# A change to a kernel

A Trainium2 kernel in Tile. Each change is traced through the code before it is run; then its result is given, and at the end why.

## The inputs

From the reference program:

~~~python
D_MODEL = 1024
BATCH = 1
SEQ = 2048
DEPTH = 1
GRID_W = 64
CTX_LEN = 256
N_MIXERS = 2
N_A_LAYERS = (DEPTH + N_MIXERS - 1) // N_MIXERS
N_B_LAYERS = DEPTH // N_MIXERS
EPS = 1e-6
HG_EXPAND = 128
HG_HEADS = D_MODEL // HG_EXPAND
HG_DK = HG_EXPAND
HG_DV = D_MODEL // HG_HEADS
HG_F = HG_HEADS * HG_DK
CHUNK = 64
D_RNN = D_MODEL
LRU_BLOCKS = 4
LRU_BW = D_RNN // LRU_BLOCKS
LRU_CONV_W = 4
LRU_C = 8.0
D_FF = 2816
FFN_CONV_W = 3
kernel_name = "hybrid_hgrn2_rglru_convffn_prefix_dit"
_drawn_inputs = setup_inputs
def setup_inputs(seed: int = 0) -> dict:
    key = jax.random.key(seed)
    ks = iter(jax.random.split(key, 32))
    nrm = lambda shape, s: jax.random.normal(next(ks), shape, jnp.float32) * s
    D = D_MODEL
    a0 = jax.random.uniform(next(ks), (N_B_LAYERS, 2, D_RNN), jnp.float32, 0.9, 0.999)
    sig = a0 ** (1.0 / LRU_C)
    lam = jnp.log(sig) - jnp.log1p(-sig)
    return {
        "x": nrm((BATCH, SEQ, D), 1.0),
        "c": nrm((BATCH, D), 1.0),
        "ctx": nrm((BATCH, CTX_LEN, D), 1.0),
        "c_ctx": nrm((D,), 1.0),
        "w_ada": nrm((DEPTH, D, 6 * D), D ** -0.5),
        "b_ada": nrm((DEPTH, 6 * D), 0.02),
        "norm_g": 1.0 + nrm((DEPTH, 2, D), 0.02),
        "hg_w_in": nrm((N_A_LAYERS, D, 5 * D), D ** -0.5),
        "hg_lb_logits": nrm((N_A_LAYERS + 1, 2, HG_F), 0.1),
        "hg_gnorm": 1.0 + nrm((N_A_LAYERS, HG_DV), 0.02),
        "hg_w_out": nrm((N_A_LAYERS, D, D), D ** -0.5),
        "lru_w_in": nrm((N_B_LAYERS, D, 2 * D_RNN), D ** -0.5),
        "lru_conv_w": nrm((N_B_LAYERS, LRU_CONV_W, D_RNN), LRU_CONV_W ** -0.5),
        "lru_conv_b": nrm((N_B_LAYERS, D_RNN), 0.02),
        "lru_wa": nrm((N_B_LAYERS, 2, LRU_BLOCKS, LRU_BW, LRU_BW), LRU_BW ** -0.5),
        "lru_ba": nrm((N_B_LAYERS, 2, D_RNN), 0.02),
        "lru_wx": nrm((N_B_LAYERS, 2, LRU_BLOCKS, LRU_BW, LRU_BW), LRU_BW ** -0.5),
        "lru_bx": nrm((N_B_LAYERS, 2, D_RNN), 0.02),
        "lru_lambda": lam,
        "lru_w_out": nrm((N_B_LAYERS, D_RNN, D), D_RNN ** -0.5),
        "ffn_w_up": nrm((DEPTH, D, 2 * D_FF), D ** -0.5),
        "ffn_conv_w": nrm((DEPTH, FFN_CONV_W, 2 * D_FF), FFN_CONV_W ** -0.5),
        "ffn_conv_b": nrm((DEPTH, 2 * D_FF), 0.02),
        "ffn_w_down": nrm((DEPTH, D_FF, D), D_FF ** -0.5),
        "final_g": 1.0 + nrm((D,), 0.02),
    }
def setup_inputs(seed=0):
    import zlib
    import numpy as np
    out = dict(_drawn_inputs(seed))
    spreads = {}
    factors = {'ctx': 8.0,
     'c_ctx': 6.804,
     'norm_g': 3.368,
     'hg_lb_logits': 8.0,
     'hg_gnorm': 4.748,
     'ffn_conv_b': 5.261,
     'final_g': 2.82}
    for name, (base, spread) in spreads.items():
        noise = np.random.default_rng([zlib.crc32(name.encode()), seed]).standard_normal(out[name].shape)
        drawn = base * np.exp(spread * noise) if base else spread * noise
        out[name] = __import__('jax').numpy.asarray(drawn.astype(out[name].dtype))
    for name, factor in factors.items():
        out[name] = (out[name] * factor).astype(out[name].dtype)
    return out
~~~

## The kernel

This version passes the check below. Parts that the changes do not touch are left out, as marked.

~~~python
import heapq
import numpy as np
from contextlib import ExitStack, contextmanager
import concourse.bass as bass
import concourse.tile as tile
import concourse.bacc as bacc
from concourse import mybir
from concourse.bass_utils import run_bass_kernel_spmd
F32 = mybir.dt.float32
F32R = mybir.dt.float32r
BF16 = mybir.dt.bfloat16
U32 = mybir.dt.uint32
AF = mybir.ActivationFunctionType
OP = mybir.AluOpType
# ... lines 15 to 17 left out
D = 1024
T = 2048
TC = 256
NH = 8
KT = 8
# ... lines 23 to 29 left out
V_C, V_CC, V_NG, V_LB, V_GN, V_BA, V_N = 0, 8, 16, 32, 64, 65, 113
V_CW, V_CB = 0, 132
V_CN = 176
UT = 4
NS = 4 * UT
SEG = 33
def body(ctx, tc, a, out):
    nc = tc.nc
    pe, act, dve, pool, sp = nc.tensor, nc.scalar, nc.vector, nc.gpsimd, nc.sync
    cst = ctx.enter_context(tc.tile_pool(name="cst", bufs=1))
    dr = ctx.enter_context(tc.tile_pool(name="dr", bufs=1, space=DRAM))
    m_rows = [dr.tile([1, D], F32, name=f"m_row{i}") for i in range(4)]
    stash = [dr.tile([128, 4, NH, 128], F32, name=f"stash{i}") for i in range(NT)]
    wsc_d = [dr.tile([128, D], F32, name=f"wsc{k}") for k in range(KT)]
    lat_d = [dr.tile([128, D], F32, name=f"lat{i}") for i in range(NT)]
    vec = cst.tile([128, V_N], F32, name="vec")
    sp.dma_start(vec, a["vecs"])
# ... lines 47 to 54 left out
    def rms_scale(dst, ss, n, width):
        dve.tensor_scalar(dst, ss, 1.0 / width, EPS, OP.mult, OP.add)
        pool.tensor_tensor(dst, dst, mhalf[:, 0:n], OP.pow)
    def split(h, l, src):
        i = act.activation(h, src, AF.Copy)
        j = dve.tensor_tensor(l, src, h.bitcast(F32), OP.subtract)
        return i.ins, j.ins
    @contextmanager
    def behind_of(pair):
        with tc.issue_after(pair[0]), tc.issue_after(pair[1]):
            yield
# ... lines 66 to 75 left out
    def normalize(xt, junk, stp, on_act=False):
        ss = stp.tile([128, 1], F32, name="ss", tag="ss", bufs=2)
        rs = stp.tile([128, 1], F32, name="rs", tag="rs", bufs=2)
        act.activation(junk, xt, AF.Square, accum_out=ss)
        rms_scale(rs, ss, 1, D)
        if on_act:
            act.activation(xt, xt, AF.Copy, scale=rs)
        else:
            dve.tensor_scalar(xt, xt, rs, None, OP.mult)
    def transpose_mod(xt, hm, g, psp, A, B, tag, bufs, on_act):
        tp = psp.tile([128, 4, 128], F32, name="tp", tag=tag, bufs=bufs)
        for j in range(4):
            k = g * 4 + j
            pe.transpose(tp[:, j, :], xt[:, k * 128:(k + 1) * 128], ident)
        for j in range(4):
            k = g * 4 + j
            if on_act:
                act.activation(hm[:, k, :], tp[:, j, :], AF.Identity, bias=B[:, k:k + 1],
                               scale=A[:, k:k + 1])
            else:
                dve.tensor_scalar(hm[:, k, :], tp[:, j, :], A[:, k:k + 1], B[:, k:k + 1],
                                  OP.mult, OP.add)
# ... lines 98 to 107 left out
    gp = pool_(c1, "gp", 2)
# ... lines 109 to 119 left out
    def put_tok(hm, t, kh):
        b = lp.tile([128, 2, 4, 128], F32R, name="stg", tag="stg", bufs=1)
        split(b[:, 0], b[:, 1], hm[:, 4 * kh:4 * kh + 4])
# ... lines 123 to 126 left out
    def load_w(h, ty):
        raw = rawp.tile([128, D], F32, name="raw", tag="raw")
        sp.dma_start(raw, a["w_in"][h, ty])
        w = wp.tile([128, 2, KT, 128], F32R, name="w", tag="w")
        split(w[:, 0], w[:, 1], raw.rearrange("p (k n) -> p k n", k=KT))
        return w
    def new_hm():
        return xp.tile([128, KT, 128], F32, name="hm", tag="hm", bufs=1)
    def load_x(xt, t, hm):
        x_tile(xt, t)
        normalize(xt, hm.rearrange("p k n -> p (k n)"), gp, on_act=True)
    HEAD0 = (2, 1, 3, 0)
    staged = {}
    def stage(t):
        tag = ("ke", "ke", "qp", "qp", "qi", "qi", "xt", "hm", "stg", "raw")[t + 2]
        p = {"xt": xp, "hm": xp, "stg": lp, "raw": rawp}.get(tag, gp)
        staged[t] = p.tile([128, D], F32, name="x0", tag=tag, bufs=1 if p in (xp, lp) else 2)
        x_tile(staged[t], t)
    def turn_tok(tp, ts, ks):
        for i, k in enumerate(ks):
            for j, t in enumerate(ts):
                pe.transpose(tp[:, i, j], staged[t][:, k * 128:(k + 1) * 128], ident)
    def modulated(hm, tp, k, m, on_act):
        if on_act:
            return act.activation(hm, tp, AF.Identity, bias=B1[m][:, k:k + 1], scale=A1[m][:, k:k + 1])
        return dve.tensor_scalar(hm, tp, A1[m][:, k:k + 1], B1[m][:, k:k + 1], OP.mult, OP.add)
    with ExitStack() as c0:
        p0s = pool_(c0, "p0s", space=PSUM)
        silv = sil.rearrange("p (two k) -> p k two", two=2)
        silp = gp.tile([128, KT, 32], F32, name="silp", tag="kt", bufs=2)
        tps = [p0s.tile([128, 2, 2, 128], F32, name="tp", tag=f"tp{g}", bufs=1) for g in range(2)]
        mp = p0s.tile([128, 512], F32, name="mps")
        mt = p0s.tile([128, 4, 128], F32, name="mt")
        tps += [p0s.tile([128, 2, 2, 128], F32, name="tp", tag=f"tp{g}", bufs=1) for g in (2, 3)]
        ada = [place(i, [128, 4, D], F32, "wada") for i in range(4)]
        junk = lp.tile([128, D], F32, name="junk", tag="stg", bufs=1)
        def ada_load(q, k, i):
            n = 2 * k + i
            q.dma_start(ada[n // 4][:, n % 4], a["w_ada"][k * 128:(k + 1) * 128, i * D:(i + 1) * D])
        def raw_w(ty):
            raw = rawp.tile([128, D], F32, name="raw", tag="raw")
            sp.dma_start(raw, a["w_in"][0, ty])
            return raw
        head0 = {}
        def split_head0(ty, raw):
# ... lines 172 to 190 stand in the diff
        late_junk = place(2, [128, D], F32, "junk")
        for k in range(KT):
            for c in range(4):
                n = 2 * k + c // 2
# ... lines 195 to 207 stand in the diff
        for i in (1, 0):
            dve.tensor_tensor(by_k(A1[i]), mv[:, 2:4, :, i], by_k(vec[:, V_BA + 8:V_BA + 16]), OP.add)
            dve.tensor_tensor(by_k(B1[i]), mv[:, 0:2, :, i], by_k(vec[:, V_BA:V_BA + 8]), OP.add)
            dve.scalar_tensor_tensor(A1[i], A1[i], 1.0, vec[:, V_NG:V_NG + 8], OP.add, OP.mult)
        hmc = [gp.tile([128, 2, 2, 128], F32, name="hm", tag="gv"[g % 2], bufs=2) for g in range(4)]
        def evict_ctx(g):
            return [modulated(hmc[g][:, i], tps[g][:, i], 2 * g + i, 1, i == 0).ins for i in range(2)]
        def split_ctx(g):
            b = cxt[:, g // 2, :, :, 2 * (g % 2):2 * (g % 2) + 2]
            return split(b[:, :, 0], b[:, :, 1], hmc[g].rearrange("p k s n -> p s k n"))
        made = evict_ctx(0)
        order = [(evict_ctx, 1), (split_ctx, 0), (evict_ctx, 2), (split_ctx, 1), (split_head0, 1),
                 (evict_ctx, 3), (split_ctx, 2), (split_ctx, 3)]
        for f, g in order:
# ... lines 222 to 238 stand in the diff
        e2 = lbw[:, 1, 0:32].rearrange("p (a b) -> p a b", a=2)
        pool.memset(eb, float(np.e))
        dve.tensor_tensor(mx, l0, l1, OP.max)
        dve.tensor_tensor(e2[:, 0], l0, mx, OP.subtract)
        dve.tensor_tensor(e2[:, 1], l1, mx, OP.subtract)
        e2f = e2.rearrange("p a b -> p (a b)")
        pool.tensor_tensor(e2f, eb, e2f, OP.pow)
        dve.tensor_tensor(mx, e2[:, 0], e2[:, 1], OP.add)
        dve.reciprocal(mx, mx)
        dve.tensor_tensor(lb, e2[:, 0], mx, OP.mult)
        dve.tensor_tensor(oml, e2[:, 1], mx, OP.mult)
    def gate_row(g, i, bias_col, p=rawp):
        sp.dma_start(g, m_rows[i].to_broadcast([128, D]))
        b = p.tile([128, D], F32, name="raw", tag="raw")
        sp.dma_start(b, a["b_ada"][:, bias_col:bias_col + D].to_broadcast([128, D]))
        dve.tensor_tensor(g, g, b, OP.add)
    wos = {}
    def w_out_part(v, k):
        i = 2 * (k // 4) + (v == "l")
        if i not in wos:
            wos[i] = place(i, [128, 4, D], F32R, "wo")
        return wos[i][:, k % 4]
    q4s = [slice(q4 * 4, (q4 + 1) * 4) for q4 in range(2)]
    def heads_core(kq, o_, t, oi_tile, small_tile, between=(), urgent=False):
        between = list(between)
        ss, rs = small_tile("ss8"), small_tile("rs8")
        ois = []
        for hs in q4s:
            oi = oi_tile()
            for j in range(4):
                h = hs.start + j
                pe.matmul(oi[:, j], kq[:, 1, h], Sb[:, h], start=True, stop=True)
            ois.append(oi)
        for hs, oi in zip(q4s, ois):
            o = o_[:, hs]
            dve.tensor_tensor(o, o, oi, OP.add)
            if between:
                between.pop(0)()
            act.activation(oi, o, AF.Square)
        def forward(hs):
            for h in hs:
                dve.scalar_tensor_tensor(Sb[:, h], Sb[:, h], decb[:, h, t:t + 1],
                                         kq[:, 0, h], OP.mult, OP.add)
        forward(range(0, 4) if urgent else range(NH))
        for hs, oi in zip(q4s, ois):
            dve.tensor_reduce(ss[:, hs], oi, AX.X, OP.add)
        if between:
            between.pop(0)()
        rms_scale(rs, ss, NH, 128)
# ... lines 288 to 290 left out
        dve.tensor_tensor(o, o, rs[:, 0:4, None].to_broadcast([128, 4, 128]), OP.mult)
        for h in range(4, NH):
            act.activation(o_[:, h], o_[:, h], AF.Copy, scale=rs[:, h:h + 1])
    def heads_turn(o_, g_, gh, gl, tp_tile):
        for hs in q4s:
            tp = tp_tile()
            for j in range(4):
                pe.transpose(tp[:, j], o_[:, hs.start + j], ident)
            dve.tensor_tensor(tp, tp, g_[:, hs], OP.mult)
            split(gh[:, hs], gl[:, hs], tp)
    first_out = []
    def mixer_scan():
# ... lines 303 to 335 left out
        clock = [0]
        agenda = []
        def at(when, f):
            heapq.heappush(agenda, (when, len(asked), f))
            asked.append(when)
# ... lines 341 to 344 left out
        def tick():
            clock[0] += 1
            run(clock[0])
        def step(z, w, r, k):
# ... lines 349 to 351 left out
            pe.matmul(z, w[:, 1, k], h, start=False, stop=k == KT - 1, skip_group_check=True)
            tick()
        def acc(z, w, rs):
            for k in range(KT):
                step(z, w, rs[k // 4], k)
# ... lines 357 to 361 left out
        def make_tok(t):
            got = []
            def load():
                got.append(xp.tile([128, D], F32, name="xt", tag="xt", bufs=1))
                got.append(new_hm())
                load_x(got[0], t, got[1])
# ... lines 368 to 370 left out
            return load, lambda: put(0), lambda: put(1)
        places = ("kv", "o", "tr")
        def unit_tok(u, k):
            tp = ps.tile([128, 1, UT, 128], F32, name="tp", tag=places[k % 3], bufs=1)
            turn_tok(tp, range(UT * u, UT * u + UT), (k,))
            hm = gp.tile([128, UT, 128], F32, name="hm", tag="g", bufs=2)
            modulated(hm, tp[:, 0], k, 0, k % 2 == 0)
            b = block(u, k // 4)[:, :, :, k % 4]
            return split(b[:, :, 0], b[:, :, 1], hm)
        def gates(d, h, u, z):
# ... lines 381 to 385 left out
            act.activation(F, F, AF.Identity, bias=lb[:, j:j + 1], scale=oml[:, j:j + 1])
        def swish(z, tag):
            x = gp.tile([128, UT, 128], F32, name=tag, tag=tag, bufs=2)
            act.activation(x, z, AF.Sigmoid)
            dve.tensor_tensor(x, z, x, OP.mult)
            return x
        def factors(h, u, t0, q):
# ... lines 393 to 395 left out
            S = gp.tile([128, 2, NS, SEG], F32, name="S", tag="S", bufs=1)[:, :, 0:ns]
            flat = lambda x: x.rearrange("p c t -> p (c t)")
            for d in range(2):
                dve.tensor_tensor_scan(flat(S[:, d]), flat(F[:, d]), flat(d1[:, 0:ns]), 0.0,
                                       OP.mult, OP.max)
            def mid(name, shape=(2, NS, 32), bufs=2):
                return gp.tile([128, *shape], F32, name=name, tag=name, bufs=bufs)
# ... lines 403 to 411 left out
            pool.tensor_tensor(pre[:, :, :, 2], pre[:, :, :, 1], tot[:, :, :, 1], OP.mult)
            pool.tensor_tensor(pre[:, :, :, 3], pre[:, :, :, 2], tot[:, :, :, 2], OP.mult)
            pool.tensor_tensor(sd, pre[:, :, :, 3], tot[:, :, :, 3], OP.mult)
            pool.tensor_copy(suf[:, :, :, 2], tot[:, :, :, 3])
            pool.tensor_tensor(suf[:, :, :, 1], suf[:, :, :, 2], tot[:, :, :, 2], OP.mult)
            pool.tensor_tensor(suf[:, :, :, 0], suf[:, :, :, 1], tot[:, :, :, 1], OP.mult)
            TBf = TB.rearrange("p r s g -> p r (s g)")
            def scaled(dst, src, w):
                w = w[..., None].to_broadcast(list(w.shape) + [32])
                dve.tensor_tensor(dst, src, w, OP.mult)
# ... lines 422 to 430 left out
            for d in range(2):
                Fr = flat(F[:, d])[:, ::-1]
                dve.tensor_tensor_scan(Fr, Fr, flat(d1)[:, ::-1], 1.0, OP.mult, OP.max)
# ... lines 434 to 437 left out
            dve.tensor_tensor(qp[:, 0], qv, F[:, 0, :, 1:SEG], OP.mult)
            dve.tensor_tensor(qp[:, 1], qv, F[:, 1, :, 32:0:-1], OP.mult)
# ... lines 440 to 454 left out
            dve.tensor_tensor(halves(qp, 1), halves(qp, 1), halves(rt, 1), OP.mult)
            kd = mid("kd", bufs=1)
            scaled(kd, ke, TBf[:, 0:4:3])
            dve.tensor_tensor(halves(ke, 0), halves(ke, 0), halves(rt, 0), OP.mult)
            return kd, sd, ke, qp, qi, qm, km
        def turned(kd, s0, n):
# ... lines 461 to 464 left out
            kt = gp.tile([128, 2, 2, 128], F32, name="kt", tag="kt", bufs=2)
            act.activation(kt[:, 0:n], tr, AF.Copy)
            return kt
        def values(z, n):
            vt = gp.tile([128, UT, 128], F32, name="vt", tag="vt", bufs=1)
            act.activation(vt[:, 0:n], z, AF.Copy)
            v = gp.tile([128, UT, 128], F32, name="v", tag="v", bufs=2)
            def turn():
# ... lines 473 to 475 left out
                act.activation(v[:, 0:n], tr, AF.Copy)
            return v, turn
        def context_state(h, kd, sd, v):
# ... lines 479 to 483 left out
            kb = gp.tile([128, 2, 128], F32, name="kb", tag="sk", bufs=2)
            act.activation(kb, kv[:, 0], AF.Copy)
            dve.tensor_copy(Sf[:, h], kv[:, 1, 0])
            dve.scalar_tensor_tensor(Sf[:, h], Sf[:, h], sd[:, 1, 1:2], kv[:, 1, 1],
                                     OP.mult, OP.add)
            dve.scalar_tensor_tensor(Sb[:, h], kb[:, 1], sd[:, 0, 0:1], kb[:, 0],
                                     OP.mult, OP.add)
# ... lines 491 to 494 left out
        def unit_steps(h, t0, made):
            kd, sd, ke, qp, qi, qm, km = made
            kts, states, vs = [], [], []
            at_ = gp.tile([128, UT, 128], F32, name="at", tag="at", bufs=2)
# ... lines 499 to 518 left out
            def stepped(p):
                if p == 0:
                    states.append(gp.tile([128, UT - 1, 128], F32, name="states", tag="states",
# ... lines 522 to 529 left out
                for i in range(1 if late else 2):
                    s = 2 * p + i
                    dve.scalar_tensor_tensor(st[s + 1], st[s], sd[:, 1, s:s + 1], kv[:, 1, i],
                                             OP.mult, OP.add)
                sk = gp.tile([128, 2, 128], F32, name="sk", tag="sk", bufs=2)
                act.activation(sk, kv[:, 0], AF.Copy)
# ... lines 536 to 542 left out
            def outputs(p):
# ... lines 544 to 556 left out
                so = gp.tile([128, 2, 128], F32, name="so", tag="so", bufs=2)
                act.activation(so[:, 0:n], o[:, 0:n], AF.Copy)
                for i in range(n):
                    q_.dma_start(stash[t0 + 2 * p + i][:, 2, h], so[:, i])
            def second():
                outputs(0)
                stepped(1)
            return scores, (vs.append, lambda: stepped(0), second, lambda: outputs(1))
        def keep_gate(h, t0, g):
            for i in range(UT):
                if is_late(h, t0 + i):
                    last_turn(g[:, i])
                else:
                    (act if h == NH - 1 and t0 >= HT else sp).dma_start(
                        stash[t0 + i][:, 3, h], g[:, i])
        spare = []
        def spare_raw():
            if not spare:
                spare.extend([hq.tile([128, 4, D], F32, name="spare", tag="cxt", bufs=1), 0])
            spare[1] += 1
            return spare[0][:, (spare[1] - 1) % 4]
# ... lines 578 to 596 stand in the diff
                    act.activation(row[:, n * 512:(n + 1) * 512], z, AF.Copy)
                sp.dma_start(m_rows[i], row)
                yield
        g1s = []
        def gate1():
# ... lines 602 to 612 stand in the diff
                p, tag = ((xp, "hm"), (xp, "xt"), (rawp, "raw"), (rawp, "raw"))[k]
                wraw[k] = p.tile([128, D], F32, name="wraw", tag=tag, bufs=1 if p is xp else 2)
            elif k % 2 == 0:
                w = wp.tile([128, 2, D], F32, name="wraw", tag="w")
                wraw[k], wraw[k + 1] = w[:, 0], w[:, 1]
            sp.dma_start(wraw[k], wsc_d[k])
        def split_out_weight(k):
            split(w_out_part("h", k), w_out_part("l", k), wraw[k])
        def load_top(hs):
            if not tops:
                tops.append(hq.tile([128, 4 * NH, 128], F32, name="top", tag="cxt", bufs=1))
                pool.tensor_copy(tops[0][:, 4 * (NH - 1):4 * (NH - 1) + 2], Sf[:, NH - 2:NH])
                gls.extend(p.tile([128, KT, 128], F32R, name="gh", tag=m, bufs=1)
                           for p, m in ((hp, "Sf"), (lp, "stg")))
            hs = slice(hs[0], hs[-1] + 1)
            for i in range(4):
# ... lines 629 to 638 stand in the diff
            r = slice(hs[0], hs[-1] + 1)
# ... lines 640 to 658 stand in the diff
            y = gp.tile([128, 2, 128], F32, name="y15", tag="so", bufs=2)
            act.activation(y[:, 0], o, AF.Square, accum_out=ss[:, 0:1])
            rms_scale(rs[:, 0:1], ss[:, 0:1], 1, 128)
            act.activation(y[:, 1], o, AF.Copy, scale=rs[:, 0:1])
            dve.scalar_tensor_tensor(Sb[:, h], Sb[:, h], decb[:, h, t:t + 1], last_kv[0][:, 1],
                                     OP.mult, OP.add)
            def turn():
                tp = ps.tile([128, 128], F32, name="tp", tag="tr")
                pe.transpose(tp, y[:, 1], ident)
                last_o.append(tp)
            at(clock[0] + 5, turn)
        def last_turn(g):
            h, tp = NH - 1, last_o[0]
            dve.tensor_tensor(tp, tp, g, OP.mult)
            split(gls[0][:, h], gls[1][:, h], tp)
            first_out.append(tuple(gls))
        rest = ada_rest()
        def head(g, h):
            w = head0 if g == h == 0 else {}
            def weight(ty):
                if ty not in w:
                    w[ty] = load_w(h, ty)
                return w[ty]
            t0 = [HT * g, HT * g + UT]
            first = g == h == 0
            made, vs, qs = {}, {}, {}
            if g == 0:
# ... lines 686 to 688 left out
                if first:
                    made_tok = []
                    for k in range(3):
                        at(clock[0] + 2 * k, lambda k=k: made_tok.append(unit_tok(0, k)))
                cv, turn = values(project(weight(3), None), 2)
                at(clock[0] + 2, turn)
                at(clock[0] + 6, lambda: context_state(h, ckd, csd, cv))
# ... lines 696 to 698 left out
            def query(u, after):
                q = swish(project(weight(0), u), "q")
                scores, made[u] = unit_steps(h, t0[u], factors(h, u, t0[u], q))
                at(clock[0] + after, scores)
            def value(u, after):
                v, turn = values(project(weight(3), u), UT)
                made[u][0](v)
                at(clock[0] + 2, turn)
                if after:
                    finish(u, after)
            def finish(u, after):
                for f, dt in zip(made[u][1:], after):
                    at(clock[0] + dt, f)
            def out_gate(u):
                keep_gate(h, t0[u], swish(project(weight(4), u), "g"))
            if first:
                zs = [ps.tile([128, UT, 128], F32, name="z", tag="pj", bufs=3) for _ in range(2)]
                def more(t):
                    with behind_of(made_tok[-1]):
                        normalize(staged[t], late_junk, gp)
                for i in range(UT):
                    at(clock[0] + 1 + 2 * i, lambda i=i: more(UT + i))
                for k in range(KT):
                    at(clock[0] + 10 + 2 * k, lambda k=k: unit_tok(1, k))
                for k in range(KT):
                    for d, z in enumerate(zs):
                        step(z, weight(2 - d), block(0, k // 4), k)
# ... lines 726 to 738 stand in the diff
                out_gate(1)
                return
            gate(0)
            query(0, 16)
            gate(1)
            last = g == 1 and h == NH - 1
            query(1, 13 if last else 14)
            if last:
                weight(4)
                for k in range(4):
                    at(clock[0] + 2 + k, lambda k=k: load_out_weight(k))
            value(0, (4, 7, 10) if last else (5, 9, 13))
            if last:
                for n, k in enumerate((4, 5, 6, 7)):
                    at(clock[0] + n, lambda k=k: load_out_weight(k))
                value(1, (3, 5, 7))
                out_gate(0)
                for k in range(4):
                    at(clock[0] + 1 + 2 * k, lambda k=k: split_out_weight(k))
            else:
                out_gate(0)
                value(1, (5, 9, 13))
            out_gate(1)
        for g in range(2):
            for h in range(NH):
                if g == 0 and 2 <= h < 6:
                    for n in range(2):
                        for i, f in enumerate(make_tok(HT + 2 * (h - 2) + n)):
                            at(clock[0] + 8 + 44 * n + 8 * i, f)
                if g == 1 and h == 0:
                    for u in range(2):
                        for kh in range(2):
# ... lines 771 to 790 stand in the diff
            split_out_weight(k)
    mixer_scan()
    c1.close()
    A2, B2 = small("A2"), small("B2")
    sh2, sc2 = small("sh2"), small("sc2")
    def mrow_T(i):
        return m_rows[i].rearrange("o (k p) -> p (o k)", p=128)
    sp.dma_start(sh2, mrow_T(1))
    sp.dma_start(sc2, mrow_T(2))
    dve.tensor_tensor(B2, sh2, vec[:, V_BA + 24:V_BA + 32], OP.add)
    dve.tensor_tensor(A2, sc2, vec[:, V_BA + 32:V_BA + 40], OP.add)
    dve.scalar_tensor_tensor(A2, A2, 1.0, vec[:, V_NG + 8:V_NG + 16], OP.add, OP.mult)
    RIGHT = ("B11", "T2", "T1", "T3", "B21", "B22", "T4")
    EARLY = ("B11", "B21", "B22")
    LEFT = {"B11": "A11", "T2": "S2", "T1": "S1", "T3": "S3", "B21": "A12", "B22": "S4", "T4": "A22"}
    RH = [128, HJ, 2, 4, 128]
    rhs_d = [{n: dr.tile(RH, F32, name=f"rhs{h}{n}") for n in RIGHT} for h in range(2)]
    NC = NFF // 2
    m_d = [[dr.tile([128, NC, HT, 128], F32, name=f"m{i}{k}") for k in range(2)] for i in range(2)]
# ... lines 810 to 825 left out
    def split_w(p, src, tag, bufs):
        w = p.tile([128, 2, 4, 128], F32R, name="w", tag=tag, bufs=bufs)
        split(w[:, 0], w[:, 1], src)
# ... lines 829 to 832 left out
    ghl2 = qp.tile([128, 2, 2, KT, 128], F32R, name="ghl", tag="ghl", bufs=1)
# ... lines 834 to 854 left out
    class Pair:
        def __init__(self, half, c):
            self.half, self.c, self.w = half, c, {}
        def load(self):
            self.raw = [raw_up(b) for b in (self.c, NFF + self.c)]
            self.src = {"A11": self.raw[0][:, 0], "A12": self.raw[0][:, 1]}
# ... lines 861 to 865 left out
        def sums_in_place(self):
# ... lines 867 to 869 left out
            act.activation(v["A11"], v["S1"], AF.Copy)
            self.src = {"S3": v["A21"], "S4": v["A12"], "S1": v["A11"], "A22": v["A22"]}
        def split(self, n, w=None):
            if n in self.w:
                return
            if n == "S3" and n not in self.src:
                s3 = self.src["A21"]
                pool.tensor_tensor(s3, self.src["A11"], s3, OP.subtract)
                self.src[n] = s3
            if n == "S4" and n not in self.src:
                s2 = self.src["S2"]
                pool.tensor_tensor(s2, self.src["A12"], s2, OP.subtract)
                self.src[n] = s2
            if w is None:
                w = wp.tile([128, 2, 4, 128], F32R, name="w", tag="w", bufs=RING)
            split(w[:, 0], w[:, 1], self.src[n])
            self.w[n] = w
    begun, behind = [], []
    first = [Pair(1, q) for q in range(2)]
    def mixer_out(c3):
# ... lines 890 to 899 left out
        def heads(t, between=()):
            if t:
                load_stash(0, 2, t - 1)
            kq, o_ = kqs2[:, t % 2], outs(t)
            heads_core(kq, o_, t, lambda: ps.tile([128, 4, 128], F32, name="oi", tag="oi"),
                       lambda n: wk.tile([128, NH], F32, name=n, tag=n), between, t == NT - 2)
        def heads_T(t):
            gh, gl = [ghl2[:, t % 2, i] for i in range(2)]
            heads_turn(outs(t), gates(t), gh, gl,
                       lambda: ps.tile([128, 4, 128], F32, name="tp", tag="tr", bufs=4))
            return gh, gl
        def residual(n, lat, gh, gl, between={}):
            cs = slice(n * 512, (n + 1) * 512)
            y = ps.tile([128, 512], F32, name="y", tag="y")
            for k in range(KT):
                pe.matmul(y, gh[:, k], w_out_part("h", k)[:, cs], start=k == 0, stop=False)
                pe.matmul(y, gh[:, k], w_out_part("l", k)[:, cs], start=False, stop=False)
                pe.matmul(y, gl[:, k], w_out_part("h", k)[:, cs], start=False, stop=k == KT - 1)
                if k in between:
                    between[k]()
            dve.tensor_tensor(lat[:, cs], lat[:, cs], y, OP.add)
        def norm_steps(lat, xn):
            ss = wn.tile([128, 1], F32, name="ss", tag="ss")
            rs = wn.tile([128, 1], F32, name="rs", tag="rs")
            act.activation(xn, lat, AF.Square, accum_out=ss)
            return (lambda: rms_scale(rs, ss, 1, D),
                    lambda: None,
                    lambda: dve.tensor_scalar(xn, lat, rs, None, OP.mult))
        odd, last_put = [], []
        def put(n, t, src):
            half, j = t // HT, t % HT // 2
            if half == 1 and n in EARLY:
                split(rhs[n][:, j, 0], rhs[n][:, j, 1], src)
# ... lines 933 to 938 left out
            split(w[:, 0], w[:, 1], src)
            act.dma_start(rhs_d[half][n][:, j], w.bitcast(F32))
        def norm2(t, xn, on_act=True):
            hm = wn.tile([128, KT, 128], F32, name="hm", tag="hm", bufs=3)
# ... lines 943 to 968 left out
        def load_lat(t):
            lat = wn.tile([128, D], F32, name="lat", tag="lat")
            sp.dma_start(lat, a["x"][t * 128:(t + 1) * 128])
            return lat
        def turn():
            gs.append(heads_T(t - 1))
            if t > 1:
                load_stash(3, 1, t - 2)
            if t > 2:
                load_stash(2, 1, t - 3)
        next_lat = load_lat(NT - 1)
        for t in range(NT - 1, -1, -1):
            lat = next_lat
            steps = ()
            if prev is not None:
                xn = wn.tile([128, D], F32, name="xn", tag="xn", bufs=1)
                steps = norm_steps(prev, xn)
            if 1 < t < NT - 1:
                heads(t - 2, steps)
            else:
                for f in steps:
                    f()
            if t:
# ... lines 992 to 998 stand in the diff
                load_rhs(1, "T2")
                for p in first:
                    p.load()
            if t == 0:
                for q, p in enumerate(first):
                    p.split("A11", hp.tile([128, 2, 4, 128], F32R, name="w", tag=("Sf", "Sb")[q],
                                           bufs=1))
                norm2(1, xn)
            residual(1, lat, *g)
            if t == NT - 1:
                turn()
                heads(t - 2)
                sp.dma_start(conv[:, 0:V_CN], a["conv"])
            if t == 0:
                load_rhs(1, "T1")
            if prev is not None and t:
                norm2(t + 1, xn)
            sp.dma_start(lat_d[t], lat)
            prev = lat
        xn = wn.tile([128, D], F32, name="xn", tag="xn", bufs=1)
# ... lines 1019 to 1023 left out
        for q, p in enumerate(first):
            p.split("A12", pl[0][:, q])
        for q, p in enumerate(first):
            p.sums(dve, *[pl[1][:, q, i].bitcast(F32) for i in range(2)])
        for q, p in enumerate(first):
            p.split("S2", pl[0][:, 2 + q])
        al = []
        for q, p in enumerate(first):
# ... lines 1032 to 1034 left out
            act.activation(u2, z, AF.Copy)
            al.append((z, u2))
        for q, p in enumerate(first):
# ... lines 1038 to 1040 left out
            act.activation(cols(ug, 0), z, AF.Copy)
# ... lines 1042 to 1062 left out
    class Middle:
# ... lines 1064 to 1076 left out
        def tap(self, i, k):
# ... lines 1078 to 1080 left out
            if k == 1:
                self.edges(i)
                self.r[i] = wk.tile([128, UW], F32, name="r", tag=f"r{i}")
                act.activation(self.r[i][:, n], x, AF.Identity, scale=cw,
                               bias=conv[:, V_CB + b:V_CB + b + 1])
            else:
                r = self.r[i][:, n]
                dve.scalar_tensor_tensor(r, x, cw, r, OP.mult, OP.add)
                if i == 0 and k == 2:
                    act.activation(r, r, AF.Silu)
        def out(self):
            n = self.n
            g, v = self.r[0][:, n], self.r[1][:, n]
            dve.tensor_tensor(v, g, v, OP.mult)
# ... lines 1095 to 1127 left out
    def right_split(s, src):
        w = wp.tile([128, 2, 512], F32R, name="wd", tag="w", bufs=RING)
        split(w[:, 0], w[:, 1], src)
# ... lines 1131 to 1139 left out
    def down_begin(i):
# ... lines 1141 to 1153 left out
        if 12 <= i:
            split(*lefts[i - 12], first_raw[i - 8])
# ... lines 1156 to 1161 left out
    def prepare(g):
# ... lines 1163 to 1165 left out
        for p in pairs[:q + 1]:
            if id(p) not in loaded:
                loaded.add(id(p))
                p.load()
                p.sums(pool, *[wk.tile([128, 4, 128], F32, name=n, tag=n) for n in ("s1", "s2")])
        pairs[q].split(LEFT[n])
# ... lines 1172 to 1180 left out
    for g, (half, s, n, q, pairs) in enumerate(todo):
# ... lines 1182 to 1185 left out
        if n == "B11":
# ... lines 1187 to 1189 left out
            act.activation(u2s[q], z, AF.Copy)
# ... lines 1191 to 1203 left out
        elif n == "B21":
# ... lines 1205 to 1207 left out
            act.activation(cols(ugs[q], 0), z, AF.Copy)
# ... lines 1209 to 1228 left out
    def gate_rows():
        gt = h2p.tile([128, 3, D], F32, name="gt", tag="rB11", bufs=1)
        g2, fg, b = [gt[:, k] for k in range(3)]
        sp.dma_start(g2, m_rows[3].to_broadcast([128, D]))
        sp.dma_start(b, a["b_ada"][:, 5 * D:].to_broadcast([128, D]))
        sp.dma_start(fg, a["final_g"].to_broadcast([128, D]))
# ... lines 1235 to 1242 left out
    def load_left(s):
        ph, c = divmod(s, NC)
# ... lines 1245 to 1256 left out
    def left_split(s, width, src, **kw):
# ... lines 1258 to 1263 left out
        split(h, l, src)
# ... lines 1265 to 1272 left out
    def load_right(s):
        ph, c = divmod(s, NC)
# ... lines 1275 to 1279 left out
        raw = []
# ... lines 1281 to 1291 left out
    def make_right(s, raw):
        ph, c = divmod(s, NC)
# ... lines 1294 to 1305 left out
    def gate2(dh, v):
        dve.tensor_tensor(v, v, st["g2"][:, dh * 512:(dh + 1) * 512], OP.mult)
    def residual2(t, dh, v):
        cs = slice(dh * 512, (dh + 1) * 512)
        lat = wk.tile([128, 512], F32, name="latd", tag="latd", bufs=3)
        sp.dma_start(lat, lat_d[t][:, cs])
        gate2(dh, v)
        dve.tensor_tensor(v, v, lat, OP.add)
# ... lines 1314 to 1316 left out
    def finish(t, vs):
        ss = wk.tile([128, 1], F32, name="ssf", tag="ssf", bufs=2)
        rs = wk.tile([128, 1], F32, name="rsf", tag="rsf", bufs=2)
        dve.tensor_tensor(ss, sums[:, 0, t:t + 1], sums[:, 1, t:t + 1], OP.add)
        rms_scale(rs, ss, 1, D)
        for i, v in enumerate(vs):
            cs = slice(i * 512, (i + 1) * 512)
            dve.scalar_tensor_tensor(v, v, rs, st["fg"][:, cs], OP.mult, OP.mult)
            sp.dma_start(out[t * 128:(t + 1) * 128, cs], v)
    def phase_end(ph, ys):
        for j, z in enumerate(ys):
            if ph == 0:
                act.activation(P[:, j], z, AF.Copy)
            elif ph == 1:
                act.activation(X[:, j], z, AF.Copy)
                later.append(lambda j=j: dve.tensor_tensor(X[:, j], P[:, j], X[:, j], OP.subtract))
            elif ph == 2:
                act.activation(V[:, j], z, AF.Copy)
                later.append(lambda j=j: residual2(2 * j, 1, V[:, j]))
            elif ph == 3:
# ... lines 1337 to 1339 left out
                act.activation(w, z, AF.Copy)
# ... lines 1341 to 1353 left out
            else:
                dve.tensor_tensor(X[:, j], X[:, j], z, OP.add)
                def c21(j=j):
                    square(2 * j + 1, 0, X[:, j])
                    finish(2 * j + 1, (X[:, j], st["c22", j]))
# ... lines 1359 to 1363 left out
    def ahead(s):
# ... lines 1365 to 1373 left out
    for s in range(N):
        ph, c = divmod(s, NC)
# ... lines 1376 to 1387 left out
        if s >= 2:
            ahead(s)
# ... lines 1390 to 1402 left out
    for s in range(N, N + NC):
        ahead(s)
# ... lines 1405 to 1411 left out
    for i, (j, cs) in enumerate(pieces):
# ... lines 1413 to 1421 left out
        if cs.start:
# ... lines 1423 to 1425 left out
            finish(2 * j, (P[:, j], v))
def layout(x, c, ctx, c_ctx, w_ada, b_ada, norm_g, hg_w_in, hg_lb_logits, hg_gnorm, hg_w_out,
# ... lines 1428 to 1433 left out
    w_in = f(hg_w_in)[0].reshape(KT, 128, 5, NH, 128).transpose(3, 2, 1, 0, 4).reshape(NH, 5, 128, D)
    w_up = f(ffn_w_up)[0].reshape(KT, 128, 2 * NFF, 128).transpose(2, 1, 0, 3).reshape(2 * NFF, 128, D)
    arrs = {"x": f(x)[0], "ctx": f(ctx)[0], "vecs": vecs, "conv": conv, "w_ada": f(w_ada)[0], "b_ada": f(b_ada),
            "w_in": w_in, "w_out": f(hg_w_out)[0], "w_up": w_up, "w_down": f(ffn_w_down)[0],
            "final_g": f(final_g).reshape(1, D)}
    return {n: np.ascontiguousarray(v) for n, v in arrs.items()}
def kernel(**inputs):
# ... lines 1441 to 1444 left out
    out = nc.dram_tensor("out_0_dram", (T, D), F32, kind="ExternalOutput").ap()
# ... lines 1446 to 1449 left out
    return r.results[0]["out_0_dram"].reshape(1, T, D)
~~~

## The check

Each version is built for the chip and then run in the instruction-level simulator with its race detector on. The run must end, and the outputs must be finite and agree with the reference within bounds. A version can fail by a data race, a semaphore race, a deadlock, NaN or inf, wrong values, a read of memory that it has not written, or a refusal by the build. The simulator fills memory that was never written with NaN and refuses most reads of bytes that still belong to an earlier tile. Tile gives a tile its slot at its first write; tiles of one tag take their slots in the order in which the code first writes them, while other ready work may be reordered; a deadlock over slots is found when the kernel is built.

## Change 1, to the kernel above

~~~diff
--- before.py
+++ after.py
@@ -172,19 +172,22 @@
             head0[ty] = w = wp.tile([128, 2, KT, 128], F32R, name="w", tag="w")
             return split(w[:, 0], w[:, 1], raw.rearrange("p (k n) -> p k n", k=KT))
         pool.memset(silp, 0.0)
+        stage(-2)
+        stage(-1)
         for k in range(2):
             ada_load(act, k, 0)
             ada_load(sp, k, 1)
         act.activation(sil, vec[:, V_C:V_C + 16], AF.Sigmoid)
         dve.tensor_tensor(sil, sil, vec[:, V_C:V_C + 16], OP.mult)
         dve.tensor_copy(silp[:, :, 0:2], silv)
+        head_raw = {}
         for k in range(2, KT):
-            if 2 <= k < 4:
-                stage(k - 4)
             ada_load(act, k, 0)
-            ada_load(act if k == KT - 1 else sp, k, 1)
-        head_raw = {ty: raw_w(ty) for ty in HEAD0[:2]}
-        for t in range(2):
+            ada_load(act if k >= KT - 2 else sp, k, 1)
+            if k == KT - 3:
+                head_raw[2] = raw_w(2)
+        head_raw[1] = raw_w(1)
+        for t in range(4):
             stage(t)
         for t in (-2, -1):
             normalize(staged[t], junk, gp)
@@ -195,13 +198,14 @@
                 pe.matmul(mp[32 * c:32 * c + 32], silp[:, k],
                           ada[n // 4][:, n % 4, c % 2 * 512:(c % 2 + 1) * 512],
                           start=k == 0, stop=k == KT - 1, skip_group_check=True)
+        made = split_head0(2, head_raw[2])
         m2 = gp.tile([128, 512], F32, name="m2", tag="q", bufs=2)
-        act.activation(m2, mp, AF.Copy)
+        with behind_of(made):
+            act.activation(m2, mp, AF.Copy)
         for j in range(4):
             pe.transpose(mt[:, j], m2[:, j * 128:(j + 1) * 128], ident)
         for g in range(4):
             turn_tok(tps[g], (-2, -1), (2 * g, 2 * g + 1))
-        split_head0(2, head_raw[2])
         mv = mt.rearrange("p j (c r) -> p c j r", c=4)
         def by_k(v):
             return v.rearrange("p (c j) -> p c j", c=2)
@@ -222,17 +226,14 @@
             with behind_of(made):
                 made = f(g, head_raw[1]) if f is split_head0 else f(g)
         head_raw[3] = raw_w(3)
-        stage(2)
-        stage(3)
         head_raw[0] = raw_w(0)
         for t in range(4, 8):
             stage(t)
         with behind_of(made):
-            for t in (0, 1):
+            for t in range(4):
                 normalize(staged[t], late_junk, gp)
-            split_head0(3, head_raw[3])
-            for t in (2, 3):
-                normalize(staged[t], late_junk, gp)
+                if t == 1:
+                    split_head0(3, head_raw[3])
         l0, l1 = vec[:, V_LB:V_LB + 16], vec[:, V_LB + 16:V_LB + 32]
         lbw = gp.tile([128, 2, 128], F32, name="lbw", tag="so", bufs=2)
         mx, eb = lbw[:, 0, 0:16], lbw[:, 0, 16:48]
@@ -578,19 +579,27 @@
         ones = small("ones", (128, 1))
         pool.memset(ones, 1.0)
         def ada_rest():
+            def load(n):
+                i, k = divmod(n, KT)
+                raw = spare_raw()
+                sp.dma_start(raw, a["w_ada"][k * 128:(k + 1) * 128, (2 + i) * D:(3 + i) * D])
+                return raw
+            ahead = load(0)
+            yield
             for i in range(4):
                 acc_ = xp.tile([128, D], F32, name="acc", tag="xt", bufs=1)
-                c = (2 + i) * D
                 for k in range(KT):
-                    raw = spare_raw()
-                    sp.dma_start(raw, a["w_ada"][k * 128:(k + 1) * 128, c:c + D])
+                    raw = ahead
+                    if KT * i + k + 1 < 4 * KT:
+                        ahead = load(KT * i + k + 1)
                     if k == 0:
                         dve.tensor_scalar(acc_, raw, sil[:, k:k + 1], None, OP.mult)
                     else:
                         dve.scalar_tensor_tensor(acc_, raw, sil[:, k:k + 1], acc_, OP.mult, OP.add)
                     if k < KT - 1:
                         yield
-                row = spare_raw()[0:1]
+                row = acc_[0:1]
+                yield
                 for n in range(2):
                     z = ps.tile([1, 512], F32, name="z", tag="pj", bufs=3)
                     pe.matmul(z, ones, acc_[:, n * 512:(n + 1) * 512], start=True, stop=True)
@@ -602,11 +611,12 @@
             g1 = xp.tile([128, D], F32, name="g1", tag="hm", bufs=1)
             gate_row(g1, 0, 2 * D)
             g1s.append(g1)
-        def out_scaled(k, then):
+        def out_scaled(k, now):
             raw = spare_raw()
             sp.dma_start(raw, a["w_out"][k * 128:(k + 1) * 128, :])
-            dve.scalar_tensor_tensor(raw, raw, vec[:, V_GN:V_GN + 1], g1s[0], OP.mult, OP.mult)
-            at(then, lambda: sp.dma_start(wsc_d[k], raw))
+            at(now + 8, lambda: dve.scalar_tensor_tensor(raw, raw, vec[:, V_GN:V_GN + 1], g1s[0],
+                                                         OP.mult, OP.mult))
+            at(now + 14, lambda: sp.dma_start(wsc_d[k], raw))
         wraw, tops, last_kv, last_o, gls = {}, [], [], [], []
         def load_out_weight(k):
             if k < 4:
@@ -629,10 +639,12 @@
                 sp.dma_start(top_part(i)[:, hs], stash[NT - 1][:, i, hs])
         def top_part(i):
             return tops[0][:, (NH - 1) * i:(NH - 1) * (i + 1)]
+        top_rs = {}
         def top_outputs(hs):
             n, t = len(hs), NT - 1
             kv, qb, o, g = [top_part(i) for i in range(4)]
             ss, rs = [gp.tile([128, NH], F32, name=m, tag=m, bufs=2) for m in ("ss8", "rs8")]
+            top_rs[hs] = rs
             oi = ps.tile([128, n, 128], F32, name="oi", tag="o")
             for j, h in enumerate(hs):
                 pe.matmul(oi[:, j], qb[:, h], Sb[:, h], start=True, stop=True)
@@ -640,19 +652,22 @@
             dve.tensor_tensor(o[:, r], o[:, r], oi, OP.add)
             for j, h in enumerate(hs):
                 act.activation(oi[:, j], o[:, h], AF.Square, accum_out=ss[:, j:j + 1])
+            rms_scale(rs[:, 0:n], ss[:, 0:n], n, 128)
             for h in hs:
                 dve.scalar_tensor_tensor(Sb[:, h], Sb[:, h], decb[:, h, t:t + 1], kv[:, h],
                                          OP.mult, OP.add)
-            rms_scale(rs[:, 0:n], ss[:, 0:n], n, 128)
+        def top_scaled(hs):
             for j, h in enumerate(hs):
-                act.activation(o[:, h], o[:, h], AF.Copy, scale=rs[:, j:j + 1])
+                o = top_part(2)[:, h]
+                act.activation(o, o, AF.Copy, scale=top_rs[hs][:, j:j + 1])
         def top_turned(hs):
             r = slice(hs[0], hs[-1] + 1)
             tp = ps.tile([128, len(hs), 128], F32, name="tp", tag="tr")
             for j, h in enumerate(hs):
                 pe.transpose(tp[:, j], top_part(2)[:, h], ident)
-            dve.tensor_tensor(tp, tp, top_part(3)[:, r], OP.mult)
-            split(gls[0][:, r], gls[1][:, r], tp)
+            g = top_part(3)[:, r]
+            dve.tensor_tensor(g, tp, g, OP.mult)
+            split(gls[0][:, r], gls[1][:, r], g)
         def last_out(o):
             h, t = NH - 1, NT - 1
             ss, rs = [gp.tile([128, NH], F32, name=m, tag=m, bufs=2) for m in ("ss8", "rs8")]
@@ -726,13 +741,14 @@
                     if k + 3 < KT:
                         made_tok.append(unit_tok(0, k + 3))
                     if k == 3:
-                        split_head0(0, head_raw[0])
+                        with behind_of(made_tok[-1]):
+                            split_head0(0, head_raw[0])
                 for d, z in enumerate(zs):
                     gates(d, h, 0, z)
                 query(0, 24)
                 value(0, ())
                 gate(1)
-                finish(0, (3, 6, 9))
+                finish(0, (3, 7, 11))
                 query(1, 18)
                 value(1, (16, 20, 24))
                 out_gate(0)
@@ -771,20 +787,22 @@
                             del tok[u, kh]
                             sp.dma_start(block(u, kh).bitcast(F32), tok_d[u][kh])
                 if g == 1 and h < NH - 2:
-                    for i in range(6):
-                        at(clock[0] + 4 + 13 * i, lambda: next(rest, None))
+                    n = 7 if h == 0 else 6
+                    for i in range(n):
+                        at(clock[0] + 4 + 78 * i // n, lambda: next(rest, None))
                 if g == 1 and h == 2:
                     at(clock[0] + 2, gate1)
                 if g == 1 and 2 <= h < 6:
                     for i in range(2):
                         at(clock[0] + 24 + 40 * i,
-                           lambda k=2 * (h - 2) + i, t=clock[0] + 30 + 40 * i: out_scaled(k, t))
+                           lambda k=2 * (h - 2) + i, t=clock[0] + 24 + 40 * i: out_scaled(k, t))
                 if g == 1 and h >= NH - 2:
                     c, hss = clock[0], ((0, 1, 2, 3), (4, 5)) if h < NH - 1 else ((NH - 2,),)
                     at(c + 8 if h < NH - 1 else c + 14, lambda hss=hss: load_top(sum(hss, ())))
                     for i, hs in enumerate(hss):
-                        at(c + 34 + 12 * i, lambda hs=hs: top_outputs(hs))
-                        at(c + 42 + 12 * i, lambda hs=hs: top_turned(hs))
+                        at(c + 34 + 14 * i, lambda hs=hs: top_outputs(hs))
+                        at(c + 42 + 14 * i, lambda hs=hs: top_scaled(hs))
+                        at(c + 46 + 14 * i, lambda hs=hs: top_turned(hs))
                 head(g, h)
         run(1 << 30)
         for k in range(4, KT):
@@ -992,7 +1010,7 @@
                 next_lat = load_lat(t - 1)
             g = gs.pop(0)
             if t == NT - 1:
-                residual(0, lat, *g, between={KT - 1: lambda: heads(t - 1)})
+                residual(0, lat, *g, between={3: lambda: heads(t - 1)})
             else:
                 residual(0, lat, *g, between={KT - 1 if t == NT - 2 else 1: turn} if t else {})
             if t == 1:
~~~

### Trace

1. The hunks, in the diff's order.
 - Prologue loads: `stage(-2)`, `stage(-1)` (tag "ke") move ahead of the `w_ada` loads. `raw_w(2)` moves into the loop at k == 5 (tag "raw"), k = 6 now loads both halves on the act queue, and `stage(2)`, `stage(3)` (tag "qi") come earlier.
 - `split_head0(2, ...)` (tag "w") moves before `m2`, whose eviction gets `behind_of(made)`.
 - The two late `stage` calls go, and the normalize loop is rewritten.
 - `ada_rest`: one-load prefetch through the 4-part `spare` tile; `row` now lies in `acc_[0:1]`; two more kinds of yield.
 - `out_scaled`: the multiply is delayed to now + 8, the store to now + 14.
 - `top_outputs` loses its scaling to `top_scaled`, through `top_rs`. `top_turned` writes its product into SBUF `g`.
 - `split_head0(0)` sits in `behind_of(made_tok[-1])`; `finish(0, (3, 7, 11))`.
 - Scheduling: 7 calls of `rest` at h == 0; top callbacks at 34, 42, 46 with stride 14.
 - `residual(0, ...)` for t == NT-1 calls `heads` at k = 3.

2. Raw and stage slots. `stage` tags by t + 2: -2, -1 "ke"; 0, 1 "qp"; 2, 3 "qi"; 4 "xt"; 5 "hm"; 6 "stg"; 7 "raw". "ke" and "qi" have two bufs and receive two tiles each. "raw" order before was 2, 1, 3, 0, stage(7). After, it is 2 (k = 5), 1, 3, 0, stage(7), which is the same. Is any head_raw key read before it exists? `split_head0(2, head_raw[2])` comes after k == 5, `head_raw[1]` is set before the `order` loop, and 3 and 0 are set as before. The `ada_load` calls still cover n = 0..15. The normalize loop gives 0, 1, split 3, 2, 3, the same sequence as before, and the staged tiles 0..3 have their loads above. No new use.

3. Does `with behind_of(made): act.activation(m2, mp, AF.Copy)` close a cycle? `made` is the pair of `.ins` returned by `split`. It needs raw 2 and a "w" slot, and this is still the first "w" tile (order 2, 1, 3, 0 kept). Nothing in that split reads `mp` or `m2`. The edge is a queue order on act only. `made` is reassigned by `made = evict_ctx(0)` before its next use. No cycle.

4. `ada_rest` yields. One after `load(0)`; per i, seven for k = 0..6, one after `row = acc_[0:1]`, one after the store. That is 1 + 4 * 9 = 37. Calls: h = 0 gives 7, h = 1..5 give 6 each, 7 + 30 = 37. Call 37 runs from the last row yield through `sp.dma_start(m_rows[i], row)` for i = 3. The store that the later `m_rows[3]` reads need is thus emitted, with no call to spare. Times at h = 0 are 4 + 78*i//7 = 4, 15, 26, 37, 48, 59, 70; at the other heads 4, 17, ..., 69. A g == 1 head makes ten projections of 8 ticks, 80 ticks, so all fire inside their head.

5. Can the prefetch be overwritten in the ring before its read? `(spare[1] - 1) % 4` reuses a part after four allocations. First trips: call 1 load(0) part 0; call 2 load(1) part 1, consume 0; call 3 load(2) part 2, consume 1. The longest wait is load(16): issued in a k = 7 call, read two calls later, 28 ticks. `out_scaled` allocates at 24 and 64 of each head from h = 2, 40 ticks apart (64 to the next 24 is also 40), so at most one allocation falls between. An `out_scaled` part lives 14 ticks, in which at most two loads occur. Both stay under four. Last trip: `KT * i + k + 1 < 4 * KT` stops at load(31), columns up to 6D. In bounds.

6. Does `row = acc_[0:1]` spoil its own source? For n = 0 the matmul reads `acc_[:, 0:512]`, then act writes `row[:, 0:512]`. For n = 1 the matmul reads 512..1023, which n = 0 never wrote. The write after read in one tile is tracked by Tile. The next `acc_` ("xt", bufs 1) is first written one call after the row store, so its slot can be released. The operands are SBUF and PSUM on act, legal.

7. `spare` and `top` share tag "cxt", bufs 1. Is spare touched after `load_top`? The last uses are at h = 5: call 36 at c + 56, `out_scaled` at 64, multiply at 72, store at 78. `load_top` comes at c6 + 8, that is c5 + 88. The order holds. `raw` and `k` are locals of each `out_scaled` call, so the lambdas bind correctly. `g1s[0]` is appended at h == 2, c + 2, before c + 24, and its `m_rows[0]` is stored by call 10, in head 1. `g1` ("hm") is last read at c5 + 72; `load_out_weight(0)` takes "hm" only in head 7. `wsc_d[7]` is stored at c5 + 78, before its load.

8. `top_scaled`. `top_rs[hs]` is keyed by the tuples (0,1,2,3), (4,5), (6,) and is set at 34 or 48, read at 42 or 56. Does "rs8" with two bufs starve? Tiles: h6 first, h6 second, h7, then `last_out`. The h7 tile needs the first's release, whose reader is emitted at c6 + 42, long before. The turned callbacks at 46 and 60 follow the scaling at 42 and 56. `ss` is written by the Squares before `rms_scale`, which only moved ahead of the Sb updates; they touch neither.

9. `dve.tensor_tensor(g, tp, g, OP.mult)`: one PSUM input, one SBUF input, SBUF output. The Trainium skill's PSUM page allows VectorE at most one PSUM tensor input, which holds. Shapes are [128, len, 128] on all. `split` then reads `g`, just written. Part 3 of `top` for those heads has no other printed reader, and the h = 7 load touches head 6 only. The overlap is exact and elementwise.

10. First head. `made_tok[-1]` at k == 3 is unit_tok(0, 6), appended just above it. Its split needs staged 0..3 and a "g" slot, not `head_raw[0]` or its "w" slot, so the added edge has no return path. Finish: with C the end of gate(1), callbacks fall at C+3, C+7, C+11. `query(1)` ends its projection at C+8 and then calls `factors`, which writes the single-buffered `kd`. `second`, with `stepped(1)`, runs at C+7, still before it. `outputs(1)` was after it (C+9) and stays after it (C+11), before the next `turn` at C+18. Lines inside `stepped` and `outputs` are left out, but the callbacks keep their side of every call to `factors` and `values`.

11. `residual` with `between={3: ...}`. The `heads` matmuls go to tag "oi" while `y` is open. Two live PSUM tiles never share a bank, so their `start=True` cannot clear y's bits (the PSUM page of the Trainium skill limits the clearing to the written bank). `heads_core` writes o_, Sb, oi and the statistics, and `load_stash` writes its stash targets; the wo tiles and `gh`, `gl` are only read by the remaining k = 4..7. The eviction of `y` follows on DVE and depends on none of them.

12. Weighing. No fault was found. The tightest new places are the exact 37 calls against 37 yields and the new single-tile ring timing; both close by the count in step 4 and by `% 4` in step 5. The riskiest access is the in-place `row = acc_[0:1]`, closed by the disjoint `n * 512` halves. What remains is slot behaviour in left-out lines, where order is unchanged. The forecast is that the version passes.

Verdict before the run: it passes the check (chance of passing: 90 in 100).

### Result

The version passed the check. It also gave the right result on a Trainium2 chip.

## Why change 1 passed

A near version produced NaN or inf:

~~~text
NonfiniteError: m_row3_63 has 131072 nan elements, 100%
~~~

From that version to this one:

~~~diff
--- before.py
+++ after.py
@@ -788,6 +788,7 @@
                             sp.dma_start(block(u, kh).bitcast(F32), tok_d[u][kh])
                 if g == 1 and h < NH - 2:
-                    for i in range(6):
-                        at(clock[0] + 4 + 13 * i, lambda: next(rest, None))
+                    n = 7 if h == 0 else 6
+                    for i in range(n):
+                        at(clock[0] + 4 + 78 * i // n, lambda: next(rest, None))
                 if g == 1 and h == 2:
                     at(clock[0] + 2, gate1)
~~~

The fragile place is the number of times the `ada_rest` generator is resumed. `next(rest, None)` is its only printed driver, and nothing drains what is left over.

The new generator stops once after `ahead = load(0)`. For each of four `i` it then stops seven times in the `k` loop, once after `row = acc_[0:1]` and once after the store: 1 + 4 × 9 = 37. `sp.dma_start(m_rows[i], row)` for i = 3 is reached only by resume 37. The line `n = 7 if h == 0 else 6` gives 7 + 5 × 6 = 37 over heads 0 to 5, with none to spare.

The near version kept `for i in range(6)`: 36 resumes. It stopped at the last row yield and never stored `m_rows[3]`. `gate_rows` broadcasts that row with `m_rows[3].to_broadcast([128, D])`. The message counts 131072 NaN elements, 100%, which is 128 × 1024, and names `m_row3_63`. The read at that broadcast is likely, since the message names no instruction.

Before the change the same 36 resumes served 4 × 8 = 32 stops, so four were spare.

The deciding rule comes from the code (a generator runs only as far as it is resumed) and from the check's statement that unwritten memory is NaN.

The trace in hindsight. The forecast was right. Step 4 decided it: it counted 37 yields against 37 calls and saw that the last call emits the `m_rows[3]` store "with no call to spare". The near version's 36 resumes and its NaN row confirm that count.

Step 10 rested partly on the left-out bodies of `stepped` and `outputs`, and step 12 on unseen slot behaviour. The pass settles both doubts for the simulator, and the correct chip result agrees.

To carry over. When a change adds or moves a `yield` in a generator driven by a fixed number of scheduled `next(rest, None)` calls, recount the resumes needed to reach its last store against the calls scheduled. The `None` default does not reveal a generator left unfinished.
